# A change to a kernel

A Trainium2 kernel in Tile. Each change is traced through the code before it is run; then its result is given, and at the end why.

## The inputs

From the reference program:

~~~python
D_MODEL = 2048
BATCH = 1
SEQ = 256
DEPTH = 1
GRID_W = 64
CTX_LEN = 256
HEAD_DIM = 128
N_HEADS = D_MODEL // HEAD_DIM
N_KV_HEADS = N_HEADS // 4
WINDOW = 128
BLOCK = 128
C_CONV = D_MODEL
CONV_K = 31
FFN_HIDDEN = -(-8 * D_MODEL // (3 * 256)) * 256
ROPE_BASE = 10000.0
ALPHA = (2.0 * DEPTH) ** 0.25
BETA = (8.0 * DEPTH) ** -0.25
EPS = 1e-6
NEG_INF = -1e30
Q_COLS = N_HEADS * HEAD_DIM
KV_COLS = N_KV_HEADS * HEAD_DIM
OFF_K = Q_COLS
OFF_V = OFF_K + KV_COLS
OFF_GLU = OFF_V + KV_COLS
OFF_GATE = OFF_GLU + 2 * C_CONV
IN_COLS = OFF_GATE + 2 * D_MODEL
kernel_name = 'hybrid_gqa_conformer_dit_layer'
_first_inputs = setup_inputs
_narrow_inputs = setup_inputs
~~~

The reference program's inputs, by name, type and shape:

~~~text
x: float32 [1, 256, 2048]
c: float32 [1, 2048]
ctx: float32 [1, 256, 2048]
c_ctx: float32 [2048]
w_mod: float32 [1, 2048, 12288]
b_mod: float32 [1, 12288]
w_in: float32 [1, 2048, 11264]
attn_sink: float32 [1, 16]
conv_w: float32 [1, 31, 2048]
conv_b: float32 [1, 2048]
conv_norm_g: float32 [1, 2048]
conv_norm_b: float32 [1, 2048]
w_attn_proj: float32 [1, 2048, 2048]
w_conv_proj: float32 [1, 2048, 2048]
w_out: float32 [1, 2048, 2048]
ln1_g: float32 [1, 2048]
ln1_b: float32 [1, 2048]
w_ffn_in: float32 [1, 2048, 11264]
w_ffn_out: float32 [1, 5632, 2048]
ln2_g: float32 [1, 2048]
ln2_b: float32 [1, 2048]
~~~

## The kernel

This version passes the check below. Parts that the changes do not touch are left out, as marked.

~~~python
from contextlib import ExitStack
import numpy as np
import concourse.bass as bass
import concourse.tile as tile
from concourse import mybir
from concourse._compat import with_exitstack
F32 = mybir.dt.float32
F32R = mybir.dt.float32r
AF = mybir.ActivationFunctionType
OP = mybir.AluOpType
AX = mybir.AxisListType
ET = mybir.EngineType
PSUM = bass.MemoryType.PSUM
P = 128
SEQ = 256
D = 2048
KT = D // P
H = 16
HKV = 4
G = H // HKV
DH = 128
FF = 5632
NF = FF // P
TAPS = 31
PAD = TAPS // 2
GRID_W = 64
ALPHA = 2.0 ** 0.25
EPS = 1e-6
NEG = -1e30
SCALE = DH ** -0.5
OFF_K = H * DH
OFF_V = OFF_K + HKV * DH
OFF_A = OFF_V + HKV * DH
OFF_GT = OFF_A + D
OFF_GA = OFF_GT + D
OFF_GC = OFF_GA + D
LOADS, HEAD_LOADS = 4, 5
RAWS = 3
SPLITS, HEAD_SPLITS = 2, 3
URGENT = 2000
PIECES = {0: (3, 2, 2, 1, 0), 1: (1, 1, 2, 1, 1), 7: (3, 2, 1, 0, 0)}
BUDGET = (3.1, 2.9, 3.1, 3.1)
EXTRA = 0.9
ROWS = (60, 35, 0, 45, 50, 70, 60, 25)
ROW_GAP = 2
G1_PE_ROWS = 8
Z_GAP = 4
LATE = 5
LAST_COLS = ((0, 512), (512, 256), (768, 256))
OUT_COLS = (((0, 1024), (1024, 1024)), ((0, 512), (512, 512), (1024, 512), (1536, 256), (1792, 256)))
SLACK = 64
WS_SHIFT, AS_SHIFT, HC_SHIFT, FO_SHIFT = 32, 32, 16, 16
SCHED = {ET.PE, ET.SP, ET.DVE}
# ... lines 54 to 76 left out
def layer(ctx, tc, x, c, cx, c_ctx, w_mod, b_mod, w_in, attn_sink, conv_w, conv_b, conv_norm_g, conv_norm_b,
          w_attn_proj, w_conv_proj, w_out, ln1_g, ln1_b, w_ffn_in, w_ffn_out, ln2_g, ln2_b, consts, out):
    nc = tc.nc
    pe, act, dve, sp = nc.tensor, nc.scalar, nc.vector, nc.sync
    cp = ctx.enter_context(tc.tile_pool(name="cp", bufs=1))
    sb = ctx.enter_context(tc.tile_pool(name="sb", bufs=1))
    pp = ctx.enter_context(tc.tile_pool(name="pp", bufs=1, space=PSUM))
    ctx.enter_context(tc.manual_schedule(engines={ET.PE, ET.SP}))
    def t16(shape, name, dt=F32):
        return sb.tile(shape, dt, name=name, tag="t16", bufs=7)
    def t8(shape, name, dt=F32):
        return sb.tile(shape, dt, name=name, tag="t8", bufs=2)
    def sg(name, shape=(P, 512), dt=F32):
        return sb.tile(list(shape), dt, name=name, tag="sg", bufs=6)
    def small(n, name):
        return sb.tile([P, n], F32, name=name, tag="small" + name, bufs=2)
    def mm(name):
        return pp.tile([P, 512], F32, name=name, tag="mm", bufs=4)
    def aux(name):
        return pp.tile([P, 512], F32, name=name, tag="aux", bufs=2)
    def big(name):
        return pp.tile([P, 2, 512], F32, name=name, tag="big", bufs=1)
    def copy(o, i):
        act.activation(o, i, AF.Copy)
    def hi_lo(hi, lo, src):
        act.activation(hi, src, AF.Copy)
        dve.tensor_sub(lo, src, hi.bitcast(F32))
    cst = cp.tile([P, 1026], F32, name="cst")
    ident = cst[:, 0:128]
    ones = cst[:, 896:1024]
    sel = cst[:, 1024:1026]
    rope_c = cst[:, 128:384].rearrange("p (t d) -> p t d", t=2)
    rope_s = cst[:, 384:640].rearrange("p (t d) -> p t d", t=2)
    masks = cst[:, 640:896].rearrange("p (t d) -> p t d", t=2)
    v1 = cp.tile([P, P], F32, name="v1")
    rows = lambda a: a.rearrange("o (k f) -> (o k) f", f=P)
    cc = cp.tile([32, P], F32, name="cc")
    sp.dma_start(cc[0:16], rows(c))
    sp.dma_start(cc[16:32], rows(c_ctx))
    sp.dma_start(cst[:, 0:128], consts[:, 0:128])
    act.dma_start(cst[:, 128:1026], consts[:, 128:1026])
    nsink = cp.tile([P, H], F32, name="nsink")
    sink = cp.tile([P, H], F32, name="sink")
    act.dma_start(v1[0:32], rows(b_mod[:, 0:2 * D]))
    vT = cp.tile([P, 112], F32, name="vT")
    cwT = cp.tile([P, 496], F32, name="cwT")
    csil = cp.tile([P, KT, 32], F32, name="csil")
    ones_d = cp.tile([P, P], F32, name="ones_d")
    shv = cp.tile([P, KT, 2], F32, name="shv")
    scv = cp.tile([P, KT, 2], F32, name="scv")
    mvx = cp.tile([P, 2, 2], F32, name="mvx")
    rsx = cp.tile([P, 2], F32, name="rsx")
    mvc = cp.tile([P, 2, 2], F32, name="mvc")
    rsc = cp.tile([P, 2], F32, name="rsc")
    mod2 = cp.tile([P, 2, KT], F32, name="mod2")
    AB = cp.tile([P, 2, KT], F32, name="AB")
    conv_bT, cn_gT, cn_bT, ln1_gT, ln1_bT = (vT[:, 32 + 16 * i:48 + 16 * i] for i in range(5))
    def root(a, b, var):
        dve.tensor_scalar(a, var, EPS, None, op0=OP.add)
        act.activation(b, a, AF.Sqrt)
    def newton(r, a, b):
        dve.reciprocal(r, b)
        dve.tensor_tensor(b, r, r, OP.mult)
        dve.scalar_tensor_tensor(b, a, -0.5, b, OP.mult, OP.mult)
        dve.scalar_tensor_tensor(r, b, 1.5, r, OP.add, OP.mult)
    units = []
    now = [0, False]
    later = {}
    def defer(f, cost, half=0, d=1):
        if now[1]:
            later.setdefault((now[0] + d, half), []).append((f, cost))
        else:
            f()
    def run_later(half):
        t = 0
        for f, cost in later.pop((now[0], half), ()):
            f()
            t += cost
        return t
    class Unit:
        pass
    def unit(kind, src, work, post=None, shape=(P, 4, 512)):
        u = Unit()
        u.kind, u.src, u.work, u.post, u.shape = kind, src, work, post, list(shape)
        u.after, u.fill, u.extra, u.keep, u.direct, u.shift = [], None, 0.0, False, False, 0
        units.append(u)
        return u
    def wsrc(w, k0, c0, nk=4, ncol=512):
        return w[k0 * P:(k0 + nk) * P, c0:c0 + ncol].rearrange("(k p) n -> p k n", p=P)
    def emit_load(u, i):
        if u.kind in ("call", "f"):
            u.src()
            return
        h = u.shape[1] // 2
        u.raw = []
        for n in range(2):
            raw = sb.tile([P, h, u.shape[2]], F32, name=f"raw{i}{n}", tag="raw", bufs=2 * RAWS)
            sp.dma_start(raw, u.src[:, h * n:h * n + h])
            u.raw.append(raw)
    def emit_split(u, i, half, defer_lo=False):
        nk, nc_ = u.shape[1:]
        h = max(1, nk // 2)
        a = h * half
        if half == 0:
            u.hi, u.lo = [], []
            if u.keep:
                u.both = t16([P, 2, nk, nc_], f"hl{i}", F32R)
        if u.keep:
            hi, lo = u.both[:, 0, a:a + h], u.both[:, 1, a:a + h]
        else:
            hi, lo = (sb.tile([P, h * nc_ + SLACK], F32R, name=f"{n}{i}_{a}", tag="w" + n, bufs=2 * SPLITS)
                      [:, u.shift:u.shift + h * nc_].rearrange("p (k c) -> p k c", k=h) for n in ("hi", "lo"))
        u.hi += [hi[:, k] for k in range(h)]
        u.lo += [lo[:, k] for k in range(h)]
        src = u.raw[half]
        with tc.high_priority(offset=URGENT):
            act.activation(hi, src, AF.Copy)
            if defer_lo:
                return lambda: dve.tensor_sub(lo, src, hi.bitcast(F32))
            dve.tensor_sub(lo, src, hi.bitcast(F32))
    def spread(v):
        return v.rearrange("p (b a c) -> p a b c", a=4, c=4)
    def mm_as(ps, xh, xl, k0, u, first, last, toks=(0, 1), nk=4, cols=None):
        for ki in range(nk):
            for i, t in enumerate(toks):
                ts = slice(P * t, P * t + P)
                a, b = xh[:, k0 + ki, ts], xl[:, k0 + ki, ts]
                f, l = first and ki == 0, last and ki == nk - 1
                outs = [(ps[i], slice(0, 512))] if cols is None else \
                    [(ps[i][n], slice(512 * j, 512 * j + 512)) for n, j in enumerate(cols)]
                outs = [[spread(v) for v in (o, u.hi[ki][:, js], u.lo[ki][:, js])] for o, js in outs]
                for o, wh, wl in outs:
                    pe.matmul(o, a, wh, start=f, stop=False, skip_group_check=True)
                    pe.matmul(o, a, wl, start=False, stop=False, skip_group_check=True)
                for o, wh, wl in outs:
                    pe.matmul(o, b, wh, start=False, stop=l, skip_group_check=True)
    def mm_ws(ps, xh, xl, k0, u, first, last):
        for ct, ki in [(ct, ki) for a in (0, 2) for ct in range(4) for ki in (a, a + 1)]:
            cs = slice(P * ct, P * ct + P)
            o = ps[ct // 2][:, 256 * (ct % 2):256 * (ct % 2) + 256]
            k, l = k0 + ki, last and ki == 3
            pe.matmul(o, u.hi[ki][:, cs], xh[:, k, :], start=first and ki == 0 and ct % 2 == 0, stop=False,
                      skip_group_check=True)
            pe.matmul(o, u.hi[ki][:, cs], xl[:, k, :], start=False, stop=False, skip_group_check=True)
            pe.matmul(o, u.lo[ki][:, cs], xh[:, k, :], start=False, stop=l, skip_group_check=True)
    def chunk(lst, mul, w, c0, x2, post, name, rate=0, late=False):
        st = {}
        held = []
        for q in range(4):
            def work(u, q=q):
                if q == 0 and not u.direct:
                    st["ps"] = [mm(f"{name}{i}") for i in range(2)]
                if u.direct:
                    st["ps"] = env["direct"]
                elif not late:
                    mul(st["ps"], x2[0], x2[1], 4 * q, u, q == 0, q == 3)
                else:
                    held.append(u)
                    mul([st["ps"][0]], x2[0], x2[1], 4 * q, u, q == 0, q == 3, (0,))
                if late and q == 3:
                    post(st["ps"], 0)
                    for n, i in enumerate((2, 3, 0, 1)):
                        mul([st["ps"][1]], x2[0], x2[1], 4 * i, held[i], n == 0, n == 3, (1,))
                        if n == 1:
                            ln1_turn(0, 0)
                            ln1_turn(0, 1)
                            ln1_finish(0, 0)
                            low = split_next()
                            ln1_finish(0, 1)
                            low.pop(0)()
                            env["low"] = low
                    ffn_first(0)
                    ln1_turn(0, 2)
                    post(st["ps"], 1)
            u = unit("w", wsrc(w, 4 * q, c0), work, (lambda: post(st["ps"])) if q == 3 and not late else None)
            u.keep = late and q < 2
            u.shift = WS_SHIFT if mul is mm_ws else AS_SHIFT
            lst.append(u)
            add_rows(rate)
    class Lazy:
        def __init__(self):
            self.v = [None, None]
        def __getitem__(self, i):
            return self.v[i]
    hT, aT, yT, mT, h2T = (Lazy() for _ in range(5))
    env = {}
    def load_x(src, name):
        xt = t16([P, 2, D], name)
        for t in range(2):
            sp.dma_start(xt[:, t, :], src[P * t:P * t + P, :])
        env[name] = xt
    class Norm:
        def __init__(self, name, mv, r):
            self.name, self.mv, self.r = name, mv, r
            self.x = env[name]
            self.st = sb.tile([P, 2, 4, 6], F32, name="st" + name, tag="st", bufs=2)
            self.tm = small(4, "rs")
        def stats(self, t, qs_=range(4)):
            for q in qs_:
                dve.bn_stats(self.st[:, t, q, :], self.x[:, t, 512 * q:512 * (q + 1)])
        def root(self, t):
            a, b = self.tm[:, 2 * t:2 * t + 1], self.tm[:, 2 * t + 1:2 * t + 2]
            dve.bn_aggr(self.mv[:, t, :], self.st[:, t])
            root(a, b, self.mv[:, t, 1:2])
        def norm(self, t):
            a, b, r = self.tm[:, 2 * t:2 * t + 1], self.tm[:, 2 * t + 1:2 * t + 2], self.r[:, t:t + 1]
            newton(r, a, b)
            for h in range(2):
                hs = slice(D // 2 * h, D // 2 * h + D // 2)
                dve.tensor_scalar(self.x[:, t, hs], self.x[:, t, hs], self.mv[:, t, 0:1], r,
                                  op0=OP.subtract, op1=OP.mult)
        def turn(self, t):
            if t == 0:
                env[self.name + "T"] = t16([P, KT, SEQ], self.name + "T")
            for q in range(4):
                ps = mm(f"{self.name}t{t}{q}")
                for i in range(4):
                    k = 4 * q + i
                    pe.transpose(ps[:, P * i:P * i + P], self.x[:, t, P * k:P * k + P], ident)
                act.activation(env[self.name + "T"][:, 4 * q:4 * q + 4, P * t:P * t + P],
                               ps.rearrange("p (k s) -> p k s", k=4), AF.Copy)
    def norm_x():
        nx, nc_ = env["nx"], env["nc"] = Norm("x", mvx, rsx), Norm("ctx", mvc, rsc)
        nx.stats(0)
        nx.root(0)
        nx.norm(0)
        nx.turn(0)
        nx.stats(1)
        nx.root(1)
        nc_.stats(0, (0,))
        nx.norm(1)
        nx.turn(1)
        nc_.stats(0, (1, 2, 3))
        nc_.root(0)
        nc_.stats(1)
        nc_.norm(0)
        nc_.root(1)
        nc_.norm(1)
    def turn_ctx():
        env["nc"].turn(0)
        env["nc"].turn(1)
        vectors2()
    def vectors():
        ps = aux("cps")
        pe.transpose(ps[:, 0:32], cc, ident[0:32, 0:32])
        dve.memset(csil, 0.0)
        act.activation(csil[:, :, 0:2], ps[:, 0:32].rearrange("p (s k) -> p k s", s=2), AF.Silu)
    def vectors2():
        ps = mm("vps")
        pe.transpose(ps[:, 0:32], v1[0:32], ident[0:32, 0:32])
        dve.tensor_copy(vT[:, 0:32], ps[:, 0:32])
    def load_vectors():
        v2 = env["v2"] = sb.tile([P, 4, P], F32, name="v2", tag="sg", bufs=6)
        cw_rows = conv_w.rearrange("t (k f) -> (t k) f", f=P)
        for i, a in enumerate((conv_b, conv_norm_g, conv_norm_b, ln1_g, ln1_b)):
            act.dma_start(v1[16 * i:16 * i + 16], rows(a))
        act.dma_start(v2[:, 0:3, :], cw_rows[0:384].rearrange("(i p) f -> p i f", p=P))
        act.dma_start(v2[0:112, 3, :], cw_rows[384:496])
        act.dma_start(sink, bass.AP(tensor=attn_sink.tensor, offset=attn_sink.offset, ap=[[0, P], [1, H]]))
    def vectors3():
        ps = aux("vps3")
        pe.transpose(ps[:, 0:80], v1[0:80], ident[0:80, 0:80])
        dve.tensor_copy(vT[:, 32:112], ps[:, 0:80])
    def vectors4():
        v2 = env["v2"]
        ps = aux("vps2")
        for i in range(4):
            n = 128 if i < 3 else 112
            pe.transpose(ps[:, P * i:P * i + n], v2[0:n, i, :], ident[0:n, 0:n])
        dve.tensor_copy(cwT, ps[:, 0:496])
        dve.tensor_scalar(nsink, sink, -1.0, None, op0=OP.mult)
        dve.tensor_scalar(ones_d, ones, 1.0 / D, None, op0=OP.mult)
    def mod_head(k0, kind):
        st = {}
        c0 = (0, D)[kind] + P * k0
        def load(q):
            if f"wm{kind}" not in env:
                env[f"wm{kind}"] = t16([P, KT, 2 * P], f"wm{kind}")
            st["w"] = env[f"wm{kind}"]
            sp.dma_start(st["w"][:, 8 * q:8 * q + 8, :], wsrc(w_mod, 8 * q, c0, 8, 2 * P))
        def evac():
            st["a"] = sg(f"moda{k0}{kind}", (P, 2 * P))
            act.activation(st["a"], st["ps"][:, 0:2 * P], AF.Copy)
        def reduce():
            ps = aux(f"modr{k0}{kind}")
            for i in range(2):
                pe.matmul(ps[:, 2 * i:2 * i + 2], st["a"][:, P * i:P * i + P], sel, start=i == 0, stop=i == 1,
                          skip_group_check=True)
            ks = slice(k0, k0 + 2)
            bm = vT[:, 16 * kind + k0:16 * kind + k0 + 2].unsqueeze(2).to_broadcast([P, 2, 2])
            r = ps[:, 0:4].rearrange("p (k s) -> p k s", s=2)
            if kind == 0:
                dve.tensor_tensor(shv[:, ks, :], r, bm, OP.add)
            else:
                dve.scalar_tensor_tensor(scv[:, ks, :], r, 1.0, bm, OP.add, OP.add)
        us = []
        for q in range(2):
            def work(u, q=q):
                if q == 0:
                    st["ps"] = aux(f"mod{k0}{kind}")
                for i in range(8):
                    j = i % 4
                    pe.matmul(st["ps"][32 * j:32 * j + 32, 0:2 * P], csil[:, 8 * q + i, :], st["w"][:, 8 * q + i, :],
                              start=q == 0 and i < 4, stop=q == 1 and i >= 4, skip_group_check=True,
                              tile_position=(0, 32 * j))
            us.append(unit("f", lambda q=q: load(q), work, evac if q == 1 else None))
        return us, reduce
    def modulate(k0, srcs=(1, 0)):
        if hT[0] is None:
            hT.v = [t16([P, KT, SEQ], "hhi", F32R), t16([P, KT, SEQ], "hlo", F32R)]
        ks = slice(k0, k0 + 2)
        for s in srcs:
            src = ("x", "ctx")[s]
            if s == 0:
                hi, lo = hT[0][:, ks, :], hT[1][:, ks, :]
            else:
                if k0 == 0:
                    hc = t8([P, 2048 + SLACK // 4], "hc", F32R)
                    env["hc"] = hc[:, HC_SHIFT:HC_SHIFT + 2048].rearrange("p (a b c s) -> p a b c s", a=2, b=2, c=2)
                hi, lo = (env["hc"][:, k0 // 2 % 2, i] for i in range(2))
            xT = env[src + "T"]
            tmp = sg(f"hm{s}{k0}", (P, 2, SEQ))
            for i in range(2):
                k = k0 + i
                dve.tensor_scalar(tmp[:, i, :], xT[:, k, :], scv[:, k, s:s + 1], shv[:, k, s:s + 1],
                                  op0=OP.mult, op1=OP.add)
            hi_lo(hi, lo, tmp)
    def rope(dst, ps, t):
        v = ps.rearrange("p (h d) -> p h d", h=G)
        dv = dst.rearrange("p (h d) -> p h d", h=G)
        cb = rope_c[:, t, :].unsqueeze(1).to_broadcast([P, G, DH])
        dve.tensor_tensor(dv, v, cb, OP.mult)
        t2 = sg("rope")
        pv = ps.rearrange("p (h a f e) -> p h a f e", h=G, a=2, f=2)
        tv = t2.rearrange("p (h a f e) -> p h a f e", h=G, a=2, f=2)
        sv = rope_s[:, t, :].rearrange("p (a f e) -> p a f e", a=2, f=2)
        for f in range(2):
            sbk = sv[:, :, f, :].unsqueeze(1).to_broadcast([P, G, 2, 32])
            dve.tensor_tensor(tv[:, :, :, f, :], pv[:, :, :, 1 - f, :], sbk, OP.mult)
        dve.tensor_add(dst, dst, t2)
    pieces = []
    def run_pieces(n):
        for _ in range(min(n, len(pieces))):
            pieces.pop(0)()
    def kv_piece(u, k0, i, kind, s):
        k = k0 + i
        if s == 0:
            if k == 0:
                env[f"kv{kind}"] = [mm(f"kv{kind}{t}") for t in range(2)]
            ps, f, l = env[f"kv{kind}"], k == 0, k == KT - 1
            hi, lo = hT[0][:, k, :], hT[1][:, k, :]
        else:
            if i == 0:
                b = env["kvb"] = big(f"kvc{k0}{kind}")
            b = env["kvb"]
            ps, f, l = [b[:, 0, :], b[:, 1, :]], i == 0, i == 1
            hi, lo = (env["hc"][:, k0 // 2 % 2, z, i, :] for z in range(2))
        cs = slice(512 * kind, 512 * kind + 512)
        for t in range(2):
            ts = slice(P * t, P * t + P)
            o, wh, wl = (spread(v) for v in (ps[t], u.hi[i][:, cs], u.lo[i][:, cs]))
            pe.matmul(o, hi[:, ts], wh, start=f, stop=False, skip_group_check=True)
            pe.matmul(o, hi[:, ts], wl, start=False, stop=False, skip_group_check=True)
            pe.matmul(o, lo[:, ts], wh, start=False, stop=l, skip_group_check=True)
        if s == 1 and i == 1:
            if "kx" not in env:
                env["kx"] = t8([P, 2, 2, 512], "kx")
                kv = t16([P, 4096], "kvt")
                env["kT"] = kv[:, 0:2048].rearrange("p (h k) -> p h k", h=HKV)
                env["v"] = kv[:, 2048:4096].rearrange("p (k f) -> p k f", k=4)
            dst = env["kx"][:, 1] if kind == 0 else env["v"][:, 2:4, :]
            if k0 > 0:
                dve.tensor_add(dst, b, dst)
            elif kind == 0:
                copy(dst, b)
            else:
                dve.tensor_copy(dst, b)
    def kv_unit(k0):
        order = ((0, 1), (0, 0), (1, 1), (1, 0))
        def work(u):
            for kind, s in order:
                for i in range(2):
                    pieces.append(lambda kind=kind, s=s, i=i: kv_piece(u, k0, i, kind, s))
        unit("w", wsrc(w_in, k0, OFF_K, 2, 1024), work, shape=(P, 2, 1024)).shift = AS_SHIFT
    def kv_rope():
        kr = env["kr"] = env["kx"][:, 0]
        env["kc"] = env["kx"][:, 1]
        for t in range(2):
            act.activation(env["v"][:, t, :], env["kv1"][t], AF.Copy)
        for t in range(2):
            rope(kr[:, t, :], env["kv0"][t], t)
    def kv_finish():
        for s, src in enumerate((env["kr"], env["kc"])):
            for t in range(2):
                ps = aux(f"kt{s}{t}").rearrange("p (h k) -> p h k", h=HKV)
                for h in range(HKV):
                    pe.transpose(ps[:, h, :], src[:, t, DH * h:DH * h + DH], ident)
                copy(env["kT"][:, :, 256 * s + P * t:256 * s + P * t + P], ps)
    def q_post(j, ps):
        if j == 0:
            s1, s2 = t16([P, 4096], "scr1"), t8([P, 2048], "scr2")
            env["p"] = s1[:, 0:2048].rearrange("p (h k) -> p h k", h=G)
            env["pT"] = s1[:, 2048:4096].rearrange("p (k q) -> p k q", k=4)
            env["qT"] = s2[:, 0:1024].rearrange("p (h s) -> p h s", h=G)
            env["qr"] = s2[:, 1024:2048].rearrange("p (t f) -> p t f", t=2)
            env["at"] = t16([P, H, SEQ], "at")
        for t in range(2):
            defer(lambda t=t: rope(env["qr"][:, t, :], ps[t], t), 2.4, 1)
    def q_transpose():
        for h2 in range(2):
            ps = aux("qt").rearrange("p (h s) -> p h s", h=2)
            for i in range(2):
                for t in range(2):
                    h = 2 * h2 + i
                    pe.transpose(ps[:, i, P * t:P * t + P], env["qr"][:, t, DH * h:DH * h + DH], ident)
            copy(env["qT"][:, 2 * h2:2 * h2 + 2, :], ps)
    def scores(j, b, h2):
        ps = big(f"s{j}{b}{h2}")
        p = env["p"]
        for i in range(2):
            pe.matmul(ps[:, i, :], env["qT"][:, 2 * h2 + i, P * b:P * b + P], env["kT"][:, j, :], start=True, stop=True)
        sm = small(10, "sm")
        ks = slice(P * (1 - b), P * (1 - b) + P)
        h0 = G * j + 2 * h2
        def first():
            dve.tensor_tensor(ps[:, :, ks], ps[:, :, ks], masks[:, b, :].unsqueeze(1).to_broadcast([P, 2, P]), OP.add)
            dve.tensor_reduce(sm[:, 0:2], ps, axis=AX.X, op=OP.max)
            dve.scalar_tensor_tensor(sm[:, 2:4], sm[:, 0:2], -SCALE, nsink[:, h0:h0 + 2], OP.mult, OP.min)
            dve.tensor_add(sm[:, 4:6], sink[:, h0:h0 + 2], sm[:, 2:4])
            for i in range(2):
                act.activation(p[:, 2 * h2 + i, :], ps[:, i, :], AF.Exp, bias=sm[:, 2 + i:3 + i], scale=SCALE,
                               accum_out=sm[:, 6 + i:7 + i])
            act.activation(sm[:, 4:6], sm[:, 4:6], AF.Exp)
        def second():
            dve.tensor_add(sm[:, 6:8], sm[:, 6:8], sm[:, 4:6])
            dve.reciprocal(sm[:, 8:10], sm[:, 6:8])
            for i in range(2):
                act.activation(p[:, 2 * h2 + i, :], p[:, 2 * h2 + i, :], AF.Copy, scale=sm[:, 8 + i:9 + i])
        defer(first, 1.9)
        defer(second, 0.2, 0, 2)
    def p_transpose(h2):
        for h in (2 * h2, 2 * h2 + 1):
            ps = aux(f"pt{h}").rearrange("p (k q) -> p k q", k=4)
            for kt in range(4):
                pe.transpose(ps[:, kt, :], env["p"][:, h, P * kt:P * kt + P], ident)
            copy(env["pT"][:, :, P * h:P * h + P], ps)
    def p_values(j, b):
        ps = mm("pv")
        for kt in range(4):
            pe.matmul(ps, env["v"][:, kt, DH * j:DH * j + DH], env["pT"][:, kt, :], start=kt == 0, stop=kt == 3)
        pv = ps.rearrange("p (h q) -> p h q", h=G)
        hs, qs = slice(G * j, G * j + G), slice(P * b, P * b + P)
        copy(env["at"][:, hs, qs], pv)
    def split_attn():
        aT.v = [t16([P, H, SEQ], "ahi", F32R), t16([P, H, SEQ], "alo", F32R)]
        for q in range(4):
            ks = slice(4 * q, 4 * q + 4)
            defer(lambda ks=ks: hi_lo(aT[0][:, ks, :], aT[1][:, ks, :], env["at"][:, ks, :]), 1.15, q % 2, 1 + q // 2)
# ... lines 535 to 537 left out
        def place(k):
            k -= KT - n
            return k // (n // 4), 4 - n // 4 + k % (n // 4)
        def start():
            acc = t8([P, D], name)
            env[name] = acc
            nc.gpsimd.memset(acc, 0.0)
            act.dma_start(acc[0:1, :], b_mod[:, c0:c0 + D])
        rows_start[name] = start
        def work(u, k):
            acc = env[name]
            for n in range(2):
                a = acc[:, D // 2 * n:D // 2 * n + D // 2]
                dve.scalar_tensor_tensor(a, u.raw[n].rearrange("p a b -> p (a b)"), csil[:, k, 0:1], a, OP.mult,
                                         OP.add)
        def work_pe(u, k):
            j, q = place(k)
            ps = aux(f"{name}p{k}")
            for i in range(4):
                pe.matmul(ps[32 * i:32 * i + 32, :], csil[:, 4 * q + i, :], u.raw[i // 2][:, i % 2, :], start=True,
                          stop=True, skip_group_check=True, tile_position=(0, 32 * i))
            a = env[name][:, 512 * j:512 * j + 512]
            defer(lambda: dve.tensor_add(a, ps, a), 0.6)
        def make(k):
            if k >= KT - n:
                j, q = place(k)
                return unit("p", wsrc(w_mod, 4 * q, c0 + 512 * j), lambda u: work_pe(u, k))
            return unit("m", w_mod[k * P:(k + 1) * P, c0:c0 + D].rearrange("p (a b) -> p a b", a=4),
                        lambda u: work(u, k))
        return make
    def mod_bcast(name):
        acc = env[name]
        def piece(j):
            ps = aux(name + f"b{j}")
            js = slice(512 * j, 512 * j + 512)
            pe.matmul(ps, ones, acc[:, js], start=True, stop=True)
            act.activation(acc[:, js], ps, AF.Copy)
        return [lambda j=j: piece(j) for j in range(4)]
    def mod_cols(name, dst):
        acc = env[name]
        def piece(j):
            ps = aux(name + f"c{j}").rearrange("p (k s) -> p k s", k=4)
            for i in range(4):
                k = 4 * j + i
                pe.transpose(ps[:, i, :], acc[:, P * k:P * k + P], ident)
            defer(lambda: dve.tensor_reduce(dst[:, 4 * j:4 * j + 4], ps, axis=AX.X, op=OP.add), 0.6)
        return [lambda j=j: piece(j) for j in range(4)]
    end_of_slot = []
    env["glu_done"] = 0
    def gt_post(j, ps):
        env[f"sg{j}"] = []
        for i in range(2):
            s = sg(f"gt{j}{i}")
            act.activation(s, ps[i], AF.Sigmoid)
            env[f"sg{j}"].append(s)
# ... lines 593 to 601 left out
        def mul():
            for i in range(2):
                dve.tensor_tensor(u[:, 2 * i:2 * i + 2, PAD:PAD + SEQ], ps[i].rearrange("p (k s) -> p k s", k=2),
                                  env[f"sg{j}"][i].rearrange("p (k s) -> p k s", k=2), OP.mult)
            env["glu_done"] = j + 1
        defer(mul, 1.2)
    def conv(j):
        y, u, k0 = env["y"], env["u"][j % 3], 4 * j
        for tap in range(TAPS):
            for ct in range(4):
                k = k0 + ct
                src = u[:, ct, tap:tap + SEQ]
                w = cwT[:, KT * tap + k:KT * tap + k + 1]
                if tap == 0:
                    dve.tensor_scalar(y[:, k, :], src, w, conv_bT[:, k:k + 1], op0=OP.mult, op1=OP.add)
                else:
                    dve.scalar_tensor_tensor(y[:, k, :], src, w, y[:, k, :], OP.mult, OP.add)
                yield 0.4
    def col_sum(src, t):
        for i in range(2):
            ks = slice(4 * i, 4 * i + 4)
            dve.tensor_add(t[:, ks, :], src[:, ks, :], src[:, 8 + 4 * i:12 + 4 * i, :])
            yield 1.14
        for n in (4, 2, 1):
            dve.tensor_add(t[:, 0:n, :], t[:, 0:n, :], t[:, n:2 * n, :])
            yield 0.06 + 0.27 * n
    def col_mean(t, name):
        ps = aux(name)[:, 0:SEQ]
        pe.matmul(ps, ones_d, t[:, 0, :], start=True, stop=True)
        env[name] = ps
# ... lines 632 to 667 left out
        def scale(q):
            ks = slice(4 * q, 4 * q + 4)
            dve.tensor_tensor(y[:, ks, :], y[:, ks, :], r.unsqueeze(1).to_broadcast([P, 4, SEQ]), OP.mult)
            for k in range(4 * q, 4 * q + 4):
                act.activation(y[:, k, :], y[:, k, :], AF.Silu, bias=cn_bT[:, k:k + 1], scale=cn_gT[:, k:k + 1])
# ... lines 673 to 683 left out
    def run_background(budget):
        credit[0] = min(credit[0] + budget, budget + 1)
        while credit[0] > 0:
            cost = next(bg, None)
            if cost is None:
                credit[0] = 0.0
                return
            credit[0] -= cost
    def finish_background():
        for _ in bg:
            for f in end_of_slot:
                f()
            end_of_slot.clear()
    def ap_post(j, ps):
        if j == 0:
            env["m1"] = t16([P, KT, SEQ], "m1")
        for i in range(2):
            def mul(i=i, ks=slice(4 * j + 2 * i, 4 * j + 2 * i + 2)):
                dve.tensor_tensor(env["m1"][:, ks, :].rearrange("p k s -> p (k s)"), ps[i], env[f"sga{j}"][i], OP.mult)
            defer(mul, 0.6)
    def gc_post(j, ps):
        if j == 0:
            env["gc"] = t16([P, KT, SEQ], "gc")
        for i in range(2):
            ks = slice(4 * j + 2 * i, 4 * j + 2 * i + 2)
            act.activation(env["gc"][:, ks, :].rearrange("p k s -> p (k s)"), ps[i], AF.Sigmoid)
# ... lines 710 to 713 left out
            def merge(i=i, ks=slice(4 * j + 2 * i, 4 * j + 2 * i + 2)):
                g = env["gc"][:, ks, :].rearrange("p k s -> p (k s)")
                m = env["m1"][:, ks, :].rearrange("p k s -> p (k s)")
                dve.tensor_tensor(g, ps[i], g, OP.mult)
                dve.tensor_add(m, m, g)
            def parts(ks=slice(4 * j + 2 * i, 4 * j + 2 * i + 2)):
                hi_lo(mT[0][:, ks, :], mT[1][:, ks, :], env["m1"][:, ks, :])
            defer(merge, 1.2, 0)
            defer(parts, 0.6, 1)
    def renorm_x():
        z = env["z"]
        for t in range(2):
            defer(lambda t=t: dve.tensor_scalar(z[:, t, :], z[:, t, :], mvx[:, t, 0:1], rsx[:, t:t + 1],
                                                op0=OP.subtract, op1=OP.mult), 1.2, t, Z_GAP)
    def residual(z, c0, nc_, ps, g, t, st=None, alpha=ALPHA):
        js = slice(c0, c0 + nc_)
        tmp = sg(f"res{t}", (P, nc_))
        dve.tensor_tensor(tmp, ps, g[:, js], OP.mult)
        if alpha is None:
            dve.tensor_add(z[:, t, js], z[:, t, js], tmp)
        else:
            dve.scalar_tensor_tensor(z[:, t, js], z[:, t, js], alpha, tmp, OP.mult, OP.add)
        if st is not None:
            w = D // st.shape[2]
            for q in range(c0 // w, (c0 + nc_) // w):
                dve.bn_stats(st[:, t, q, :], z[:, t, w * q:w * q + w])
    def wo_post(j, ps, t=None):
        if j == 0:
            env["st1"] = sb.tile([P, 2, 4, 6], F32, name="st1", tag="st", bufs=2)
        if t is None:
            for i in range(2):
                defer(lambda i=i: residual(env["z"], 512 * j, 512, ps[i], env["g1"], i, env["st1"]), 1.8, i)
        else:
            residual(env["z"], 512 * j, 512, ps[t], env["g1"], t, env["st1"])
            ln1(t)
# ... lines 749 to 753 left out
        def norm(q):
            hs = slice(512 * q, 512 * q + 512)
            dve.tensor_scalar(z[:, t, hs], z[:, t, hs], mv[:, 0:1], r, op0=OP.subtract, op1=OP.mult)
# ... lines 757 to 779 left out
        def rest(q):
            ln1_turn(1, q)
            ln1_finish(1, q)
        for q in (2, 3):
            ffn[q - 2].after.append(lambda q=q: rest(q))
    def ln1_turn(t, q):
        z = env["z"]
        if (t, q) == (1, 2):
            env["n1"] = big("n1")
        ps = env["n1"][:, q - 2, :] if t == 1 and q >= 2 else (aux, aux, mm, mm)[q](f"n{t}{q}")
        ps = env[f"n{t}{q}"] = ps.rearrange("p (k s) -> p k s", k=4)
        for i in range(4):
            k = 4 * q + i
            pe.transpose(ps[:, i, :], z[:, t, P * k:P * k + P], ident)
    def ffn_first(t):
        if t == 0:
            env["direct"] = [mm(f"fg0{i}") for i in range(2)]
        for ki in range(4):
            for ct in range(4):
                o = env["direct"][ct // 2][:, 256 * (ct % 2) + P * t:256 * (ct % 2) + P * t + P]
                pe.matmul(o, ffn[0].raw[ki // 2][:, ki % 2, P * ct:P * ct + P], env[f"h2q0{t}"][:, ki, :],
                          start=t == 0 and ki == 0 and ct % 2 == 0, stop=False, skip_group_check=True)
    def ln1_finish(t, q, parts=1):
        assert env["ab"]
        ps, ts = env[f"n{t}{q}"], slice(P * t, P * t + P)
# ... lines 805 to 815 left out
    def ab():
        dve.scalar_tensor_tensor(AB[:, 0, :], mod2[:, 1, :], 1.0, ln1_gT, OP.add, OP.mult)
        dve.scalar_tensor_tensor(AB[:, 1, :], mod2[:, 1, :], 1.0, ln1_bT, OP.add, OP.mult)
        dve.tensor_add(AB[:, 1, :], AB[:, 1, :], mod2[:, 0, :])
        env["ab"] = True
    def bcast_rows(a, b, name):
        t = t16([P, 2, D], name)
        for i, s in enumerate((a, b)):
            act.dma_start(t[:, i, :], bass.AP(tensor=s.tensor, offset=s.offset, ap=[[0, P], [1, D]]))
        env[name] = t
    def x_new(t):
        z, l = env["z"], env["ln1"]
        dve.tensor_tensor(z[:, t, :], z[:, t, :], l[:, 0, :], OP.mult)
        dve.tensor_tensor(z[:, t, :], z[:, t, :], l[:, 1, :], OP.add)
    def fg_post(j, ps):
        if j == 0:
            env["hid"] = [t16([P, KT, SEQ], f"hid{i}") for i in range(3)]
        env[f"sgf{j}"] = []
        for i in range(2):
            s = sg(f"fg{j}{i}")
            act.activation(s, ps[i], AF.Silu)
            env[f"sgf{j}"].append(s)
    def fu_post(j, ps):
        for i in range(2):
            k = 4 * j + 2 * i
            o = env["hid"][k // KT][:, k % KT:k % KT + 2, :].rearrange("p k s -> p (k s)")
            dve.tensor_tensor(o, ps[i], env[f"sgf{j}"][i], OP.mult)
# ... lines 843 to 846 left out
        def work(u):
            if first:
                if hf == 0:
                    env["fo0"] = [[mm(f"fo0{t}{j}") for j in range(2)] for t in range(2)]
                else:
                    b = big("fo1")
                    env["fo1"] = [[b[:, 0, :], b[:, 1, :]], [aux("fo10"), aux("fo11")]]
            fo = env[f"fo{hf}"]
            if late:
                i = q - (nq - LATE)
                if i == 0:
                    env["held"] = []
                    env["hr"] = [t8([P, 2, 4, SEQ], "hr0", F32R)]
                if i == 2:
                    env["hr"].append(t16([P, 2, 2 * LATE - 4, SEQ], "hr1", F32R))
                b, n = (env["hr"][0], 2 * i) if i < 2 else (env["hr"][1], 2 * i - 4)
                hr = [b[:, s, n:n + 2, :] for s in range(2)]
            else:
                hr = [sg(f"hr{hf}{q}{i}", (P, 2, SEQ), F32R) for i in range(2)]
            hi_lo(hr[0], hr[1], env["hid"][k // KT][:, k % KT:k % KT + 2, :])
            if not late:
                if hf == 1 and q == nq - LATE - 1:
                    mm_as(fo[:1], hr[0], hr[1], 0, u, False, False, (0,), nk=2, cols=(0, 1))
                    mm_as([[fo[1][0]]], hr[0], hr[1], 0, u, False, False, (1,), nk=2, cols=(0,))
                    mm_as([[fo[1][1]]], hr[0], hr[1], 0, u, False, True, (1,), nk=2, cols=(1,))
                    return
                mm_as(fo, hr[0], hr[1], 0, u, first, last, nk=2, cols=(0, 1))
                return
            env["held"].append((u, hr))
            if i == 1:
                residual(env["z"], 1536, 512, fo[1][1], env["g2"], 1)
            mm_as(fo[:1], hr[0], hr[1], 0, u, first, last, (0,), nk=2, cols=(0, 1))
            if last:
                for j in range(2):
                    fo_res(1, 0, j)
                ln2(0)
                for c0, n in LAST_COLS:
                    cs = slice(c0, c0 + n)
                    o = fo[1][0] if c0 == 0 else mm(f"fol{c0}")[:, 0:n]
                    for v, h in env["held"]:
                        for ki in range(2):
                            ts = slice(P, 2 * P)
                            f, l = c0 > 0 and v is env["held"][0][0] and ki == 0, v is u and ki == 1
                            pe.matmul(o, h[0][:, ki, ts], v.hi[ki][:, cs], start=f, stop=False,
                                      skip_group_check=True)
                            pe.matmul(o, h[0][:, ki, ts], v.lo[ki][:, cs], start=False, stop=False,
                                      skip_group_check=True)
                            pe.matmul(o, h[1][:, ki, ts], v.hi[ki][:, cs], start=False, stop=l,
                                      skip_group_check=True)
                    residual(env["z"], 1024 + c0, n, o, env["g2"], 1, env["st2"], ALPHA if c0 == 0 else None)
                ln2(1)
# ... lines 898 to 901 left out
    def fo_res(hf, t, j):
        if "st2" not in env:
            env["st2"] = sb.tile([P, 2, 8, 6], F32, name="st2", tag="st2", bufs=1)
        residual(env["z"], 1024 * hf + 512 * j, 512, env[f"fo{hf}"][t][j], env["g2"], t, env["st2"])
# ... lines 906 to 909 left out
        def first(q):
            hs = slice(512 * q, 512 * q + 512)
            dve.scalar_tensor_tensor(z[:, t, hs], z[:, t, hs], mv[:, 0:1], l[:, 0, hs], OP.subtract, OP.mult)
# ... lines 913 to 926 left out
    rows_make = {n: mod_row(n, D * i) for n, i in (("g1", 2), ("sh2", 3), ("sc2", 4), ("g2", 5))}
    rows_left = [(n, k) for n in ("g1", "sh2", "sc2", "g2") for k in range(KT)]
    rows_done = {"g1": lambda: mod_bcast("g1"), "sh2": lambda: mod_cols("sh2", mod2[:, 0, :]),
                 "sc2": lambda: mod_cols("sc2", mod2[:, 1, :]) + [lambda: defer(ab, 0.3)],
# ... lines 931 to 933 left out
    def plan_start(name):
        plan.extend([rows_start[name], None])
        due[1] = len(plan)
    plan_start("g1")
    def add_rows(rate):
        due[0] += rate
        due[1] -= 1
        if plan:
            f = plan.pop(0)
            if f:
                units[-1].after.append(f)
        if due[0] >= 100 and due[1] < 0 and rows_left and (rows_left[0][0] != "g2" or "ffn" in env):
            due[0] -= 100
            n, k = rows_left.pop(0)
            rows_make[n](k)
            if k == KT - 1:
                if n == "g1":
                    plan_start("sh2")
                plan.extend([None] * ROW_GAP + [lambda f=f, n=n: later_done(n, f) for f in range(5)])
                if n in ("sh2", "sc2"):
                    plan_start("sc2" if n == "sh2" else "g2")
    pieces_of = {}
    def later_done(n, i):
        if n not in pieces_of:
            pieces_of[n] = rows_done[n]()
        if i < len(pieces_of[n]):
            pieces_of[n][i]()
    def call(f):
        return unit("call", lambda: None, lambda u: f())
    call(vectors)
    unit("call", lambda: load_x(x, "x"), lambda u: None)
    unit("call", lambda: load_x(cx, "ctx"), lambda u: None)
    call(norm_x)
    for gi in range(KT // 2):
        us, red0 = mod_head(2 * gi, 0)
        if gi == 0:
            call(turn_ctx)
        us1, red1 = mod_head(2 * gi, 1)
        us = us + us1
        for i, u in enumerate(us):
            u.after.append(lambda i=i, n=PIECES.get(gi, PIECES[0]): run_pieces(n[i]))
        us1[0].after.append(red0)
        def end(gi=gi, red1=red1):
            run_pieces(PIECES.get(gi, PIECES[0])[4])
            red1()
            if gi > 0:
                modulate(2 * gi)
                return
            emit_split(units[KV0], KV0, 0)
            modulate(0, (1,))
            emit_split(units[KV0], KV0, 1)
            modulate(0, (0,))
            state["split"] = KV0 + 1
        if gi == 2:
            us[0].after.append(load_vectors)
        if gi == 4:
            us[1].after.append(vectors3)
        if gi == 5:
            us[1].after.append(vectors4)
        call(end)
        kv_unit(2 * gi)
        if gi == 0:
            KV0 = len(units) - 1
    HEAD = len(units)
    call(lambda: run_pieces(100))
    call(kv_rope)
    call(lambda: dve.memset(csil[:, :, 1:2], 0.0))
    glu, qs, pairs, gcu, cpu, wou, ffn, fo = ([] for _ in range(8))
    def glu_chunk(j, rate):
        chunk(glu, mm_ws, w_in, OFF_GT + 512 * j, hT, lambda ps: gt_post(j, ps), f"gt{j}", rate)
        chunk(glu, mm_ws, w_in, OFF_A + 512 * j, hT, lambda ps: a_post(j, ps), f"a{j}", rate)
    for j in range(3):
        glu_chunk(j, ROWS[min(j, 1)])
    for j in range(4):
        chunk(qs, mm_as, w_in, 512 * j, hT, lambda ps, j=j: q_post(j, ps), f"q{j}", ROWS[2])
    glu_chunk(3, ROWS[2])
    def ga(j):
        chunk(pairs, mm_ws, w_in, OFF_GA + 512 * j, hT, lambda ps: gt_post(f"a{j}", ps), f"ga{j}", ROWS[3])
    def ap(j):
        chunk(pairs, mm_ws, w_attn_proj, 512 * j, aT, lambda ps: ap_post(j, ps), f"ap{j}", ROWS[3])
# ... lines 1014 to 1017 left out
    for j in range(4):
        if j == 3:
            unit("call", lambda: load_x(x, "z"), lambda u: renorm_x())
        chunk(cpu, mm_ws, w_conv_proj, 512 * j, yT, lambda ps, j=j: cp_post(j, ps), f"cp{j}", ROWS[5])
    for j in range(4):
        chunk(wou, mm_as, w_out, 512 * j, mT, lambda ps, t=None, j=j: wo_post(j, ps, t), f"wo{j}", ROWS[6],
              late=j == 3)
    assert rows_left[0] == ("g2", 0)
    env["ffn"], due[0] = True, 0
    for j in range(11):
        chunk(ffn, mm_ws, w_ffn_in, 512 * j, h2T, lambda ps, j=j: fg_post(j, ps), f"fg{j}", ROWS[7] if j else 0)
        chunk(ffn, mm_ws, w_ffn_in, FF + 512 * j, h2T, lambda ps, j=j: fu_post(j, ps), f"fu{j}", ROWS[7] if j else 0)
    for hf in range(2):
        for q in range(NF // 2):
            fo.append(ffn_out_unit(hf, q))
    glu[0].after.append(kv_finish)
    seq = qs + glu[24:] + pairs
    todo = [[] for _ in range(32)]
# ... lines 1036 to 1043 left out
    for u, t in zip(seq, todo):
        for n, f, a in sorted(t, key=lambda x: x[0]):
            u.after.append(lambda f=f, a=a: f(*a))
            u.extra += (3.5, 1.7, 1.8, 1.8)[n]
    seq[24].after.append(split_attn)
    for us, n in ((glu[8:24], 0), (qs + glu[24:], 1), (pairs, 2), (gcu, 3)):
        for u in us:
            u.fill = n
    pairs[-1].after.append(lambda: env.update(ap_done=True))
    gcu[-1].after.append(lambda: finish_background())
    ffn[0].direct = True
    ffn[8].after.append(lambda: bcast_rows(ln1_g, ln1_b, "ln1"))
    ffn[16].after.append(lambda: x_new(0))
    ffn[18].after.append(lambda: x_new(1))
    fo[1].after.append(lambda: bcast_rows(ln2_g, ln2_b, "ln2"))
    for i in range(4):
        fo[NF // 2 + 1 + 2 * i].after.append(lambda i=i: fo_res(0, i // 2, i % 2))
    state = {"split": 0}
    def split_next():
        n = state["split"]
        while units[n].direct:
            n += 1
        state["split"] = n + 1
        return [emit_split(units[n], n, h, True) for h in range(2)]
    loaded = ahead = 0
    mid = ExitStack()
    mid.enter_context(tc.manual_schedule(engines=SCHED | {ET.Activation}))
# ... lines 1071 to 1094 left out
        def more():
            if u is wou[-1] or split >= (min(loaded, HEAD) if i < HEAD - 1 else loaded):
                return False
            if now[1]:
                return u.kind not in "mp" and sum(v.kind == "w" for v in units[i:split]) < SPLITS
            return split < i + (SPLITS if i >= HEAD else 0 if split <= KV0 else HEAD_SPLITS)
# ... lines 1101 to 1127 left out
_INS = ['x', 'c', 'ctx', 'c_ctx', 'w_mod', 'b_mod', 'w_in', 'attn_sink', 'conv_w', 'conv_b', 'conv_norm_g',
        'conv_norm_b', 'w_attn_proj', 'w_conv_proj', 'w_out', 'ln1_g', 'ln1_b', 'w_ffn_in', 'w_ffn_out', 'ln2_g',
        'ln2_b']
_OUT = (SEQ, D)
def kernel(**inputs):
# ... lines 1133 to 1136 left out
    for name in _INS:
# ... lines 1138 to 1140 left out
        args.append(nc.dram_tensor(f"in_{name}_dram", a.shape, F32, kind="ExternalInput").ap())
    arrays["consts_dram"] = constants()
    args.append(nc.dram_tensor("consts_dram", arrays["consts_dram"].shape, F32, kind="ExternalInput").ap())
    args.append(nc.dram_tensor("out_0_dram", _OUT, F32, kind="ExternalOutput").ap())
# ... lines 1145 to 1149 left out
~~~

## The check

Each version is built for the chip and then run in the instruction-level simulator with its race detector on. The run must end, and the outputs must be finite and agree with the reference within bounds. A version can fail by a data race, a semaphore race, a deadlock, NaN or inf, wrong values, a read of memory that it has not written, or a refusal by the build. The simulator fills memory that was never written with NaN and refuses most reads of bytes that still belong to an earlier tile. Tile gives a tile its slot at its first write; tiles of one tag take their slots in the order in which the code first writes them, while other ready work may be reordered; a deadlock over slots is found when the kernel is built.

## Change 1, to the kernel above

~~~diff
--- before.py
+++ after.py
@@ -38,7 +38,7 @@
 RAWS = 3
 SPLITS, HEAD_SPLITS = 2, 3
 URGENT = 2000
-PIECES = {0: (3, 2, 2, 1, 0), 1: (1, 1, 2, 1, 1), 7: (3, 2, 1, 0, 0)}
+PIECES = {0: (3, 2, 2, 1, 0), 1: (0, 0, 1, 1, 0), 7: (3, 2, 1, 0, 0)}
 BUDGET = (3.1, 2.9, 3.1, 3.1)
 EXTRA = 0.9
 ROWS = (60, 35, 0, 45, 50, 70, 60, 25)
@@ -114,7 +114,7 @@
     sp.dma_start(cc[0:16], rows(c))
     sp.dma_start(cc[16:32], rows(c_ctx))
     sp.dma_start(cst[:, 0:128], consts[:, 0:128])
-    act.dma_start(cst[:, 128:1026], consts[:, 128:1026])
+    act.dma_start(cst[:, 896:1026], consts[:, 896:1026])
     nsink = cp.tile([P, H], F32, name="nsink")
     sink = cp.tile([P, H], F32, name="sink")
     act.dma_start(v1[0:32], rows(b_mod[:, 0:2 * D]))
@@ -261,7 +261,7 @@
     hT, aT, yT, mT, h2T = (Lazy() for _ in range(5))
     env = {}
     def load_x(src, name):
-        xt = t16([P, 2, D], name)
+        xt = env[name] if name in env else t16([P, 2, D], name)
         for t in range(2):
             sp.dma_start(xt[:, t, :], src[P * t:P * t + P, :])
         env[name] = xt
@@ -285,8 +285,8 @@
                 hs = slice(D // 2 * h, D // 2 * h + D // 2)
                 dve.tensor_scalar(self.x[:, t, hs], self.x[:, t, hs], self.mv[:, t, 0:1], r,
                                   op0=OP.subtract, op1=OP.mult)
-        def turn(self, t):
-            if t == 0:
+        def turn(self, t, after=lambda: None):
+            if self.name + "T" not in env:
                 env[self.name + "T"] = t16([P, KT, SEQ], self.name + "T")
             for q in range(4):
                 ps = mm(f"{self.name}t{t}{q}")
@@ -295,27 +295,27 @@
                     pe.transpose(ps[:, P * i:P * i + P], self.x[:, t, P * k:P * k + P], ident)
                 act.activation(env[self.name + "T"][:, 4 * q:4 * q + 4, P * t:P * t + P],
                                ps.rearrange("p (k s) -> p k s", k=4), AF.Copy)
+                if q == 0:
+                    after()
     def norm_x():
-        nx, nc_ = env["nx"], env["nc"] = Norm("x", mvx, rsx), Norm("ctx", mvc, rsc)
+        nx = Norm("x", mvx, rsx)
         nx.stats(0)
         nx.root(0)
         nx.norm(0)
         nx.turn(0)
         nx.stats(1)
         nx.root(1)
-        nc_.stats(0, (0,))
         nx.norm(1)
         nx.turn(1)
-        nc_.stats(0, (1, 2, 3))
+        vectors2()
+    def norm_ctx():
+        nc_ = env["nc"] = Norm("ctx", mvc, rsc)
+        nc_.stats(0)
         nc_.root(0)
         nc_.stats(1)
         nc_.norm(0)
         nc_.root(1)
         nc_.norm(1)
-    def turn_ctx():
-        env["nc"].turn(0)
-        env["nc"].turn(1)
-        vectors2()
     def vectors():
         ps = aux("cps")
         pe.transpose(ps[:, 0:32], cc, ident[0:32, 0:32])
@@ -327,6 +327,7 @@
         dve.tensor_copy(vT[:, 0:32], ps[:, 0:32])
     def load_vectors():
         v2 = env["v2"] = sb.tile([P, 4, P], F32, name="v2", tag="sg", bufs=6)
+        act.dma_start(cst[:, 128:896], consts[:, 128:896])
         cw_rows = conv_w.rearrange("t (k f) -> (t k) f", f=P)
         for i, a in enumerate((conv_b, conv_norm_g, conv_norm_b, ln1_g, ln1_b)):
             act.dma_start(v1[16 * i:16 * i + 16], rows(a))
@@ -351,6 +352,8 @@
         c0 = (0, D)[kind] + P * k0
         def load(q):
             if f"wm{kind}" not in env:
+                if kind == 1:
+                    env["ctxT"] = t16([P, KT, SEQ], "ctxT")
                 env[f"wm{kind}"] = t16([P, KT, 2 * P], f"wm{kind}")
             st["w"] = env[f"wm{kind}"]
             sp.dma_start(st["w"][:, 8 * q:8 * q + 8, :], wsrc(w_mod, 8 * q, c0, 8, 2 * P))
@@ -381,7 +384,7 @@
                               tile_position=(0, 32 * j))
             us.append(unit("f", lambda q=q: load(q), work, evac if q == 1 else None))
         return us, reduce
-    def modulate(k0, srcs=(1, 0)):
+    def modulate(k0, srcs=(1, 0), mid=lambda: None):
         if hT[0] is None:
             hT.v = [t16([P, KT, SEQ], "hhi", F32R), t16([P, KT, SEQ], "hlo", F32R)]
         ks = slice(k0, k0 + 2)
@@ -400,6 +403,7 @@
                 k = k0 + i
                 dve.tensor_scalar(tmp[:, i, :], xT[:, k, :], scv[:, k, s:s + 1], shv[:, k, s:s + 1],
                                   op0=OP.mult, op1=OP.add)
+            mid()
             hi_lo(hi, lo, tmp)
     def rope(dst, ps, t):
         v = ps.rearrange("p (h d) -> p h d", h=G)
@@ -452,7 +456,7 @@
             else:
                 dve.tensor_copy(dst, b)
     def kv_unit(k0):
-        order = ((0, 1), (0, 0), (1, 1), (1, 0))
+        order = ((0, 1), (0, 0), (1, 1), (1, 0)) if k0 else ((0, 0), (1, 0), (0, 1), (1, 1))
         def work(u):
             for kind, s in order:
                 for i in range(2):
@@ -961,13 +965,13 @@
     def call(f):
         return unit("call", lambda: None, lambda u: f())
     call(vectors)
-    unit("call", lambda: load_x(x, "x"), lambda u: None)
-    unit("call", lambda: load_x(cx, "ctx"), lambda u: None)
+    def load_first():
+        load_x(x, "x")
+        env["ctx"] = t16([P, 2, D], "ctx")
+    unit("call", load_first, lambda u: None)
     call(norm_x)
     for gi in range(KT // 2):
         us, red0 = mod_head(2 * gi, 0)
-        if gi == 0:
-            call(turn_ctx)
         us1, red1 = mod_head(2 * gi, 1)
         us = us + us1
         for i, u in enumerate(us):
@@ -979,11 +983,12 @@
             if gi > 0:
                 modulate(2 * gi)
                 return
-            emit_split(units[KV0], KV0, 0)
-            modulate(0, (1,))
+            modulate(0, (0,), emit_split(units[KV0], KV0, 0, True))
             emit_split(units[KV0], KV0, 1)
-            modulate(0, (0,))
             state["split"] = KV0 + 1
+        if gi == 1:
+            us[0].after.append(lambda: env["nc"].turn(0))
+            us[1].after.append(lambda: env["nc"].turn(1, lambda: modulate(0, (1,))))
         if gi == 2:
             us[0].after.append(load_vectors)
         if gi == 4:
@@ -994,6 +999,8 @@
         kv_unit(2 * gi)
         if gi == 0:
             KV0 = len(units) - 1
+            units[KV0].after.append(lambda: run_pieces(4))
+            unit("call", lambda: load_x(cx, "ctx"), lambda u: norm_ctx())
     HEAD = len(units)
     call(lambda: run_pieces(100))
     call(kv_rope)
~~~

### Trace

1. The hunks in order:
- `PIECES[1]` drops from six pieces to two.
- The early `cst` load shrinks to columns 896:1026. Columns 128:896 move to `load_vectors`.
- `load_x` reuses an existing `env[name]`.
- `turn` gains an `after` hook, run after q = 0. It creates its `T` tile only if that is absent.
- `norm_x` loses the ctx work and gains `vectors2`. A new `norm_ctx` appears and `turn_ctx` goes.
- `mod_head.load` calls t16 for `ctxT` before `wm1`.
- `modulate` gains `mid`.
- `kv_unit(0)` gets the order `((0, 0), (1, 0), (0, 1), (1, 1))`.
- `load_first` calls t16 for `ctx` without writing it.
- The gi = 0 `end` modulates only x. At gi = 1 the ctx turns run after `us[0]` and `us[1]`, with `modulate(0, (1,))` inside the second turn.
- `units[KV0].after` gets `run_pieces(4)`, followed by a call unit that loads and normalises ctx.

Tags touched include t16 (7 slots), t8 (2), mm (4), aux, big, whi/wlo.

2. Does anything read `cst[:, 128:896]` before `load_vectors` at gi = 2? `rope_c` and `rope_s` cover 128:640 and are read by `rope`, first in `kv_rope` after `HEAD`. `masks` covers 640:896 and is read in `scores`, later still. Setup reads only `ident` (0:128), `sel` (1024:1026) and `ones` (896:1024), and all of these are still loaded early. This closes.

3. Is `vT[:, 0:32]` written before `reduce` reads it? `vectors2` now ends `norm_x`, which precedes every `mod_head` unit, and its source `v1[0:32]` is loaded at the top. `load_vectors` overwrites `v1` only at gi = 2. Closed.

4. Does t16 run out? By first write the tiles are x, wm0, wm1, ctx, xT, hhi, hlo and ctxT, in nearly that order; the exact place of ctx depends on the loader, which is left out. That makes eight tiles for seven slots. x is last read by the transposes of `nx.turn(1)`, which come before hhi, hlo and ctxT are written, so the eighth tile takes its slot. `kvt` is ninth and is first written at a `kind == 1, s == 1, i == 1` piece. By then ctx has had its last read in `turn(1)`. The early `t16` calls for `ctx` and `ctxT` take nothing until the first write. No shortage here.

5. Does `modulate(0, (1,))` read a complete `ctxT`? It reads k = 0 and 1 over all 256 tokens. `turn(0)` wrote tokens 0:128, and the hook runs after q = 0 of `turn(1)`, which wrote k = 0..3 for tokens 128:256. `scv` and `shv` columns s = 1 come from gi = 0's `red0` and `red1`, and those write both columns. `env["hc"]` is made here because k0 is 0, before `modulate(2)` at the end of gi = 1. Closed.

6. Is `mid` sound? `emit_split(..., True)` returns the deferred `dve.tensor_sub(lo, src, ...)`. `modulate(0, (0,), ...)` has one s, so it runs exactly once, before any piece reads `u.lo`. Fine.

7. How do the mm slots fare with the new piece order? The definition is `tag="mm", bufs=4`, and each tile is [P, 512] fp32, one 2 KiB bank. mm 4, aux 2 and big 2 fill all 8 banks, as the Trainium skill's PSUM geometry gives, so there is no spare bank.

By hand: KV0's `work` appends eight pieces, in the order (kind 0, s 0) i = 0, 1; (kind 1, s 0) i = 0, 1; (0, 1) twice; (1, 1) twice. `units[KV0].after` then does `run_pieces(4)`.
- Piece 1 has s == 0 and k == 0: `env[f"kv{kind}"] = [mm(f"kv{kind}{t}") for t in range(2)]` makes kv00 and kv01. Its matmuls write both, so two mm slots go.
- Piece 2 accumulates into them at k = 1.
- Piece 3 has kind 1 and k == 0: kv10 and kv11 take the third and fourth slots.
- Piece 4 accumulates at k = 1.

All four mm slots are now held. These are accumulators with `l = k == KT - 1`, so their groups run to k = 15 in the gi = 7 pieces. Their readers are `act.activation(env["v"][:, t, :], env["kv1"][t], ...)` and `rope(kr[:, t, :], env["kv0"][t], t)` in `kv_rope`, after `HEAD`. A release needs all accessors, so none of the four comes free before `kv_rope`.

8. What asks for mm between those points? At gi = 1, `us[0].after` runs `env["nc"].turn(0)`, whose loop has `ps = mm(f"{self.name}t{t}{q}")` and then `pe.transpose(ps[:, ...])`. That asks for ctxt00 with zero mm slots free, and `turn(1)` asks for four more tiles.

In the former version `turn_ctx` ran at gi = 0, before any kv piece existed, and the first x piece followed all the turns. That order is what the change removes. `vectors2` also uses mm but moved earlier into `norm_x`, so it is safe. `vectors3`, `vectors4`, `reduce` and `kv_finish` use aux.

9. Can the scheduler get round it? PE is under `manual_schedule`, so its instructions keep code order. The ctxt00 transposes stand ahead of the k = 2..15 matmuls into kv0 and kv1 and of `run_pieces(100)`. Tiles of one tag are also first written in code order. The transpose waits for a kv tile's release, the release waits for `kv_rope`, and `kv_rope` waits for matmuls queued behind the transpose. The cycle is complete.

10. Could `run_pieces(4)` find an empty list? The driver loop that runs `after` is left out. The name, and uses such as `pairs[-1].after` setting `ap_done` and `glu[0].after` running `kv_finish`, point to it following the unit's work. Only if it preceded the work would the four pieces not have run by `turn(0)`; the new `PIECES[1]` total of two (4 + 2 = 6, the old total) shows that they are meant to have run.

11. Other places, briefly. The leftover pieces after gi = 1 are two, as before, so the whi/wlo slot pressure from gi = 2 is the same. Slot 0 of `hc` is rewritten at the end of gi = 2, after the last two k0 = 0 ctx pieces run in gi = 2's `us[0]`. Both close.

12. Weighing: the one fault found is a circular wait over mm slots, and it does not depend on timing. No operand is illegal, and no read of unwritten bytes comes before it. The forecast is a deadlock, found as the kernel is built, at the first ctx transpose of gi = 1.

Verdict before the run: it deadlocks (chance of passing: 4 in 100).

### Result

The version deadlocked.

~~~text
DeadlockException: Deadlock detected!
Tile ctxt00_325 (needed by I-326, InstMatmult from kernel.py::295) is waiting for a slot of tag 'mm' of pool 'pp' (bufs=4); all of that tag's slots are held by kv00_256, kv01_257, kv10_270, kv11_271.
If the tiles on a line above must be live at the same time, raise bufs= for their tag or give some of them another tag.
  line 1152, in kernel: with tile.TileContext(nc) as tc:
~~~

## Trying a fix

Steps 7 to 9 found it: `ctxt00_325` is the first transpose tile of `turn(0)`, and `kv00_256`, `kv01_257`, `kv10_270`, `kv11_271` hold all four `mm` slots. The ctx turns need other banks; `aux` has a slot left beside `mod20`, without touching the kv order.

~~~diff
--- before.py
+++ after.py
@@ -290,5 +290,5 @@
                 env[self.name + "T"] = t16([P, KT, SEQ], self.name + "T")
             for q in range(4):
-                ps = mm(f"{self.name}t{t}{q}")
+                ps = (mm if self.name == "x" else aux)(f"{self.name}t{t}{q}")
                 for i in range(4):
                     k = 4 * q + i
~~~

The x turns keep `mm`, before any kv tile; the ctx turns no longer ask for it. During `turn(0)`, `mod20` holds one of two `aux` slots; each ctx tile is copied out by the Scalar engine before the next, so the other slot can serve all four. `turn(1)` needs no more. The shape and bank count stay unchanged. The main risk is a second fault in the left-out driver order. Chance of passing: 86 in 100.

The patched version passed the check.

The pass confirms that the circular wait is gone and that no second fault shows in the check; the patched version was not run on a chip. The patch cures the fault for the check and keeps the whole change. It gives up the four `mm` slots for the ctx turns: each tile now waits for one of two `aux` slots. That `mod20` holds one during `turn(0)` rests on the left-out driver loop.

## Why change 1 failed

The cause is the circular wait that steps 7 to 9 trace and the message reports. In the kernel that passed before, `turn_ctx` ran in gi = 0, before any kv piece, so the same `mm` calls found slots that ACT copies freed.

On a chip. The build stops while the instructions are being ordered, so no program exists and nothing reaches a chip.

The trace in hindsight. Steps 7 to 9 decided it and hold. Step 10 rested on the left-out driver loop; the message settles its doubt, since all four kv tiles were held. Steps 4, 5, 6 and 11 closed doubts that the failing build did not settle, since it stopped at `ctxt00_325` and nothing was run. The patched version passes with those lines unaltered, so the check raises nothing there.

To carry over. When a change makes tiles hold their slots from an earlier point, count the tag's slots that they hold until their last reader, and look for any tile of that tag that the code first writes in between. If no slot is left for that tile, and the holders' last reader waits for it through data or through the order of an engine kept in code order, the build deadlocks.
